# A change to a kernel

A Trainium2 kernel in raw Bass. Each change is traced through the code before it is run; then its result is given, and at the end why.

## The inputs

From the reference program:

~~~python
D_MODEL = 1024
BATCH = 1
SEQ = 2048
DEPTH = 1
DEC_BATCH = 8
DEC_SEQ = 16
PAST_LEN = 4096
CHUNK = 64
HEAD_DIM = 64
SWA_HEADS = 8
SWA_KV_HEADS = 2
SWA_GROUP = SWA_HEADS // SWA_KV_HEADS
WINDOW = 128
WIN_CHUNKS = WINDOW // CHUNK
SWA_WIDTH = SWA_HEADS * HEAD_DIM
SWA_KV_WIDTH = SWA_KV_HEADS * HEAD_DIM
SB_HEADS = 8
SB_WIDTH = SB_HEADS * HEAD_DIM
SB_BLOCK = 128
MEM_TOKENS = 256
MEM_HEADS = 4
MEM_HEAD_DIM = 128
MEM_WIDTH = MEM_HEADS * MEM_HEAD_DIM
N_BRANCH = 3
ROPE_THETA = 10000.0
EPS = 1e-6
IN_SIZES = (SWA_WIDTH, SWA_KV_WIDTH, SWA_KV_WIDTH, SWA_WIDTH,
            SB_WIDTH, SB_WIDTH, SB_WIDTH, SB_WIDTH,
            MEM_WIDTH, MEM_WIDTH, N_BRANCH * D_MODEL)
IN_WIDTH = 2 * SWA_WIDTH + 2 * SWA_KV_WIDTH + 4 * SB_WIDTH + 2 * MEM_WIDTH + N_BRANCH * D_MODEL
kernel_name = 'hybrid_swa_sink_stickbreak_memxattn_step'
_drawn_inputs = setup_inputs
def setup_inputs(seed: int = 0) -> dict:
    key = jax.random.key(seed)
    ks = jax.random.split(key, 24)
    f32 = jnp.float32
    def nrm(k, shape, scale):
        return jax.random.normal(k, shape, f32) * scale
    swa_rows = min(WINDOW, PAST_LEN)
    return {
        'x_prompt': nrm(ks[0], (BATCH, SEQ, D_MODEL), 1.0),
        'x_sample': nrm(ks[1], (DEC_BATCH, DEC_SEQ, D_MODEL), 1.0),
        'mem_prompt': nrm(ks[2], (BATCH, MEM_TOKENS, D_MODEL), 1.0),
        'cache_swa_k': nrm(ks[3], (DEPTH, DEC_BATCH, swa_rows, SWA_KV_HEADS, HEAD_DIM), 1.0),
        'cache_swa_v': nrm(ks[4], (DEPTH, DEC_BATCH, swa_rows, SWA_KV_HEADS, HEAD_DIM), 1.0),
        'cache_sb_k': nrm(ks[5], (DEPTH, DEC_BATCH, PAST_LEN, SB_HEADS, HEAD_DIM), 1.0),
        'cache_sb_v': nrm(ks[6], (DEPTH, DEC_BATCH, PAST_LEN, SB_HEADS, HEAD_DIM), 1.0),
        'cache_mem_k': nrm(ks[7], (DEPTH, DEC_BATCH, MEM_TOKENS, MEM_HEADS, MEM_HEAD_DIM), 1.0),
        'cache_mem_v': nrm(ks[8], (DEPTH, DEC_BATCH, MEM_TOKENS, MEM_HEADS, MEM_HEAD_DIM), 1.0),
        'g_norm': 1.0 + nrm(ks[9], (DEPTH, D_MODEL), 0.02),
        'w_in': nrm(ks[10], (DEPTH, D_MODEL, IN_WIDTH), D_MODEL ** -0.5),
        'swa_sinks': nrm(ks[11], (DEPTH, SWA_HEADS), 0.5),
        'g_mem': 1.0 + nrm(ks[12], (DEPTH, D_MODEL), 0.02),
        'w_mem_kv': nrm(ks[13], (DEPTH, D_MODEL, 2 * MEM_WIDTH), D_MODEL ** -0.5),
        'w_br_a': nrm(ks[14], (DEPTH, SWA_WIDTH, D_MODEL), SWA_WIDTH ** -0.5),
        'w_br_b': nrm(ks[15], (DEPTH, SB_WIDTH, D_MODEL), SB_WIDTH ** -0.5),
        'w_br_c': nrm(ks[16], (DEPTH, MEM_WIDTH, D_MODEL), MEM_WIDTH ** -0.5),
        'w_out': nrm(ks[17], (DEPTH, D_MODEL, D_MODEL), D_MODEL ** -0.5),
        'g_final': 1.0 + nrm(ks[18], (D_MODEL,), 0.02),
    }
def setup_inputs(seed=0):
    import zlib
    import numpy as np
    out = dict(_drawn_inputs(seed))
    spreads = {}
    factors = {'g_norm': 2.819, 'swa_sinks': 64.0, 'g_mem': 2.9, 'g_final': 8.4}
    for name, (base, spread) in spreads.items():
        noise = np.random.default_rng([zlib.crc32(name.encode()), seed]).standard_normal(out[name].shape)
        drawn = base * np.exp(spread * noise) if base else spread * noise
        out[name] = __import__('jax').numpy.asarray(drawn.astype(out[name].dtype))
    for name, factor in factors.items():
        out[name] = (out[name] * factor).astype(out[name].dtype)
    return out
~~~

## The kernel

This version passes the check below. Parts that the changes do not touch are left out, as marked.

~~~python
import concourse.bass as bass
from concourse import mybir
from contextlib import ExitStack
F32 = mybir.dt.float32
F32R = mybir.dt.float32r
BF16 = mybir.dt.bfloat16
ACT = mybir.ActivationFunctionType
ALU = mybir.AluOpType
AX = mybir.AxisListType
P = 128
D = 1024
KC = D // P
SEQ = 2048
DB, DT = 8, 16
# ... lines 15 to 17 left out
MEM = 256
# ... lines 19 to 25 left out
QA, KA, VA, GA, QB, KB, VB, GB, QC, GC, GM = 0, 4, 5, 6, 10, 14, 18, 22, 26, 30, 34
GROUPS = [(0, 512), (512, 512), (1024, 512), (1536, 384), (1920, 256)]
class Bank:
    def __init__(self, nc, stack, tag):
        self.nc, self.stack, self.tag, self.sems = nc, stack, tag, []
# ... lines 31 to 33 left out
    def sb(self, name, shape, dtype=F32):
        return self.stack.enter_context(self.nc.sbuf_tensor(f"{self.tag}_{name}", shape, dtype))
    def ps(self, name, shape=(P, 512), dtype=F32):
        return self.stack.enter_context(self.nc.psum_tensor(f"{self.tag}_{name}", list(shape), dtype))
    def sem(self, name):
        self.sems.append(self.nc.alloc_semaphore(f"{self.tag}_{name}"))
        return self.sems[-1]
def f32(ap):
    return ap.bitcast(F32)
def wait(eng, sem, count):
    if not isinstance(count, int) or count > 0:
        eng.wait_ge(sem, count)
def phase_normalize(nc, block, d, hid, ident, w_raw, w_hi, w_lo):
    tiles = [("m", 0), ("m", 1)] + [("x", t) for t in range(NT + 1)]
    LAST = len(tiles) - 1
# ... lines 49 to 51 left out
    with ExitStack() as stack:
        m = Bank(nc, stack, "nrm")
        hid_m = [m.sb(f"hidden_mem_{n}", [P, KC, MEM], F32R) for n in ("hi", "lo")]
# ... lines 55 to 68 left out
        squared, rooted, inverted, scaled, turned, hi_done, lo_done = (m.sem(x) for x in (
            "squared", "rooted", "inverted", "scaled", "turned", "hi_done", "lo_done"))
        w_loaded = [m.sem(f"w_loaded{u}") for u in (0, 1)]
        w_hi_done, w_lo_done = m.sem("w_hi_done"), m.sem("w_lo_done")
# ... lines 73 to 217 left out
        return m, dict(turned=turned, scaled=scaled, lo_done=lo_done, w_lo_done=w_lo_done, kv_summed=kv_summed, kv_out=kv_out,
                       rows_copied=rows_copied, tiles=len(tiles), chunks=NMC)
# ... lines 220 to 226 stand in the diff
    Z, R, ZR, YC, TB = 4, 4, 3, 2, 3
# ... lines 228 to 234 left out
        c, (first, width) = chunks[n // G][0], GROUPS[n % G]
# ... lines 236 to 261 left out
        w_loaded = [m.sem(f"w_loaded{u}") for u in (0, 1)]
        w_hi_done, w_lo_done = m.sem("w_hi_done"), m.sem("w_lo_done")
        summed, emptied, turned, rows_copied = (m.sem(x) for x in ("summed", "emptied", "turned", "rows_copied"))
        cos_done, sin_done, rope_done = (m.sem(x) for x in ("cos_done", "sin_done", "rope_done"))
        z_stored = [m.sem(f"z_stored{s}") for s in range(Z)]
# ... lines 267 to 271 left out
        hid_stored = m.sem("hid_stored")
# ... lines 273 to 275 left out
            sp.wait_ge(nrm["turned"], nrm["tiles"])
# ... lines 277 to 336 left out
            act.wait_ge(nrm["turned"], nrm["tiles"])
# ... lines 338 to 459 left out
    order, done, n = [], 0, 0
# ... lines 461 to 467 left out
def phase_stick(nc, block, d, ident, hid_last, w_raw, w_hi, w_lo, places, prj, prj_bank):
# ... lines 469 to 473 left out
    N = len(units)
    def width(n):
        _, kind, a, b = units[n]
# ... lines 477 to 482 left out
    kblocks = [n for n in decodes if units[n][3] != NEW]
# ... lines 484 to 501 stand in the diff
    def shares():
        weight = [(4 + width(n) // P if units[n][1] == "p" else 4 if n in news else 5) for n in range(N)] + [6] * LAG_O
        cost = [3 * (w + 32) for _, _, _, w in gpieces]
        per = KC * sum(cost[LEAD:-KEEP]) / sum(weight)
# ... lines 506 to 518 left out
    share, rest_of_gates = shares()
    ends_in = {seg[0]: s for s, seg in enumerate(share) if seg and seg[2] == KC}
    ended_at = {s: p for p, s in ends_in.items()}
# ... lines 522 to 525 left out
    with ExitStack() as stack:
# ... lines 527 to 530 left out
        early, q_split = places[0:2], places[2:4]
        k_split = [early, [m.sb(f"k_{x}1", [P, SEQ], F32R) for x in ("hi", "lo")]]
# ... lines 533 to 540 left out
        a_t = [m.sb(f"a_t{i}", [P, 2, 512]) for i in (0, 1)]
# ... lines 542 to 546 left out
        od = m.sb("od", [P, P])
        g_out = m.sb("g_out", [P, 512])
# ... lines 549 to 552 left out
        mask_loaded, masks, zeroed, ones_set = (m.sem(x) for x in ("mask_loaded", "masks", "zeroed", "ones_set"))
        kq_loaded = [m.sem(f"kq_loaded{g}") for g in range(4)]
        v_loaded, early_loaded = m.sem("v_loaded"), m.sem("early_loaded")
        gate_loaded = [m.sem(f"gate_loaded{i}") for i in (0, 1)]
        u_stored = [m.sem(f"u_stored{i}") for i in (0, 1)]
# ... lines 558 to 562 left out
        z_done, sig_done, left_done, a_done = (m.sem(x) for x in ("z_done", "sig_done", "left_done", "a_done"))
        a_turned, a_copied = ([m.sem(f"{x}{i}") for i in (0, 1)] for x in ("a_turned", "a_copied"))
        o_added, o_taken, gated = (m.sem(x) for x in ("o_added", "o_taken", "gated"))
# ... lines 566 to 572 stand in the diff
            beta[n] = betas[x % 4]
        for x, n in enumerate(news):
            beta[n] = beta_new[x % 2]
        def beta_before(n):
            ring, size = (news, 2) if n in news else (wide, 4)
            x = ring.index(n) - size
# ... lines 579 to 588 stand in the diff
            return slice(first, first + w)
        @block.sync
        def _(sp):
# ... lines 592 to 615 left out
            def load_new(r, a):
# ... lines 617 to 621 left out
                for hp in (0, 1):
                    sp.dma_start(qd[a][HD * hp:HD * hp + HD, :, DT * hp:DT * hp + DT],
# ... lines 624 to 632 stand in the diff
                queries = f32(early[0][:, :]).rearrange("p (c n) -> p c n", c=8)
                for kv in (0, 1):
# ... lines 635 to 640 stand in the diff
# ... lines 641 to 645 left out
            for sem, count in prj["rows_stored"]:
                sp.wait_ge(sem, count)
# ... lines 648 to 654 stand in the diff
# ... lines 655 to 663 left out
# ... lines 664 to 669 stand in the diff
# ... lines 670 to 686 left out
        def _(pe):
            def gates(p, k0, k1):
                v, c, off, w = gpieces[p]
                x = GC_N * v + c
                if k0 == 0:
                    if x < 2:
                        pe.wait_ge(prj["w_lo_done"], prj["chunks"] - 1 + x)
                    wait(pe, w_lo_done, x - 1)
                    if p >= 1 and bank_before(p) >= 0:
                        pe.wait_ge(g_emptied, bank_before(p) + 1)
# ... lines 697 to 703 stand in the diff
                    last = pe.matmul(out, w_lo[x % 2][:, k, :], hi, start=False, stop=k == KC - 1)
                if k1 == KC:
                    last.then_inc(g_summed, 1)
# ... lines 707 to 807 left out
            for s in range(N + LAG_O):
# ... lines 809 to 814 left out
                if 0 <= s - LAG_T < N:
# ... lines 816 to 830 stand in the diff
                wait(act, w_loaded, 16 * (x - 2))
                act.wait_ge(g_summed, w_last[x - 2] + 1)
                act.activation(w_hi[x % 2][:, :, :], w_raw[:, :, :], ACT.Copy).then_inc(w_hi_done, 1)
            def after_piece(p):
# ... lines 835 to 846 stand in the diff
# ... lines 847 to 853 left out
            def copy_k(n):
# ... lines 855 to 859 left out
# ... lines 860 to 867 stand in the diff
                if s - 1 in ended_at:
                    after_piece(ended_at[s - 1])
                if s < N:
# ... lines 871 to 880 stand in the diff
            for a in (0, 1):
                dve.memset(qd[a][:, :, :], 0.0).then_inc(zeroed, 1)
# ... lines 883 to 935 left out
            def copy_k(n):
# ... lines 937 to 939 left out
                for c in (0, 2):
                    dve.wait_ge(kd_turned, 4 * i + c + 1)
# ... lines 942 to 947 stand in the diff
                    dve.wait_ge(a_turned[p], n + 1 if p == 0 else with_two(n))
                    dve.tensor_copy(a_t[n % 2][0:keys, p, 0:cols], turn_bank[0:keys, p, 0:cols]).then_inc(a_copied[p], 1)
            for s in range(N + LAG_O):
# ... lines 951 to 954 left out
                if 0 <= s - LAG_T < N:
# ... lines 956 to 972 stand in the diff
            def after_piece(p):
                store_gates(p)
                if p in w_last and w_last.index(p) + 2 < WN:
                    pool.wait_ge(g_summed, p + 1)
                    rest_w(w_last.index(p) + 2)
# ... lines 978 to 1004 left out
            for s in range(N + LAG_O + 1):
                if s - 1 in ended_at:
                    after_piece(ended_at[s - 1])
                if s < N:
# ... lines 1009 to 1023 stand in the diff
              35: ("on", 0, 0), 38: ("n", 1, 0), 44: ("on", 1, 0)}
# ... lines 1025 to 1027 left out
    N = len(units)
    at = {u: n for n, u in enumerate(units)}
    soft = [n for n in range(N) if units[n][0] in ("w", "m", "s", "n")]
# ... lines 1031 to 1038 left out
    zT, qk = d["zT"], d["qkT"]
# ... lines 1040 to 1043 left out
    with ExitStack() as stack:
        m = Bank(nc, stack, "att")
        wk, wv = m.sb("wk", [P, DB, P]), m.sb("wv", [P, DB, P])
# ... lines 1047 to 1065 stand in the diff
        top, neg_top, sink_gap, sink_exp, total, inverse = ([m.sb(f"{x}{i}", [P, 4]) for i in (0, 1)] for x in (
# ... lines 1067 to 1074 stand in the diff
        masks_loaded, sinks_loaded = m.sem("masks_loaded"), m.sem("sinks_loaded")
# ... lines 1076 to 1080 left out
        masks, negs, zeroed, wq_done = m.sem("masks"), m.sem("negs"), m.sem("zeroed"), m.sem("wq_done")
        k_hi_done, k_lo_done, q_hi_done, q_lo_done = (m.sem(x) for x in ("k_hi_done", "k_lo_done", "q_hi_done", "q_lo_done"))
        scored, topped, negated, gapped, exped = (m.sem(x) for x in ("scored", "topped", "negated", "gapped", "exped"))
        wholed, totaled, normed, turned, added = (m.sem(x) for x in ("wholed", "totaled", "normed", "turned", "added"))
        act_copied, dve_copied = m.sem("act_copied"), m.sem("dve_copied")
        taken = [m.sem(f"taken{i}") for i in (0, 1)]
        wk_loaded, wq_loaded, mq_loaded, sg_loaded, od_loaded = (m.sem(x) for x in (
            "wk_loaded", "wq_loaded", "mq_loaded", "sg_loaded", "od_loaded"))
# ... lines 1089 to 1094 stand in the diff
            elif n in by_dve:
                eng.wait_ge(dve_copied, upto(n, by_dve))
# ... lines 1097 to 1101 left out
        @block.sync
        def _(sp):
# ... lines 1104 to 1109 stand in the diff
                    for hp in (0, 1):
# ... lines 1111 to 1128 left out
            def load_s_values(b):
                if b >= 4:
# ... lines 1131 to 1137 stand in the diff
            sp.dma_start(sinks[:, :], d["swa_sinks"][0, :].partition_broadcast(P)).then_inc(sinks_loaded, 16)
            sp.dma_start(f32(mk_lo[:, :, :]), d["mT"][0:4, :, :].rearrange("c p n -> p c n")).then_inc(mk_loaded, 16)
# ... lines 1140 to 1185 left out
        def _(pe):
# ... lines 1187 to 1308 left out
            for sem, count in stk["a_copied"]:
                pe.wait_ge(sem, count)
            pe.wait_ge(*stk["o_taken"])
# ... lines 1312 to 1317 stand in the diff
                    turn(s - LAG_T)
# ... lines 1319 to 1321 left out
        def _(act):
# ... lines 1323 to 1342 left out
            def copy_t(n):
# ... lines 1344 to 1350 left out
                else:
                    act.activation(prob_t[x % 2][:, :, :], t_bank[:, :, :], ACT.Copy).then_inc(act_copied, 1)
# ... lines 1353 to 1364 stand in the diff
                tok = slice(512 * x, 512 * x + 512)
# ... lines 1366 to 1449 left out
            dve.tensor_scalar(neg_sinks[:, :].rearrange("p (x v j) -> p x v j", x=2, v=2), sinks[:, :].rearrange("p (v x j) -> p x v j", x=2, v=2),
# ... lines 1451 to 1461 stand in the diff
                    leave(s - LAG_T)
# ... lines 1463 to 1468 left out
                if s == at["tw", 0, 0]:
                    dve.wait_ge(wq_loaded, 16 * 12)
                    dve.tensor_copy(wq_b[:, :, :, :], wq[:, :, :].rearrange("p h (b t) -> p b h t", t=DT)).then_inc(wq_done, 1)
                    dve.tensor_scalar(neg_sink[:, :], sink[:, :], -1.0, None, ALU.mult).then_inc(negs, 1)
# ... lines 1473 to 1478 stand in the diff
                part = (slice(None), slice(None), slice(T % 2 * P, T % 2 * P + P))
# ... lines 1480 to 1487 left out
            def store(p):
                tok = slice(256 * p, 256 * p + 256)
                for bank, last in ((0, ("w", 2 * p + 1, 1)), (1, ("m", 2 * p + 1, 0))):
                    pool.wait_ge(taken[bank], upto(at[last], ends[bank]))
# ... lines 1492 to 1497 stand in the diff
                    store(units[s - LAG_O - 1][1] // 2)
                if s in soft:
                    normalise(s)
            pool.wait_ge(taken[0], upto(at["s", 1, 0], ends[0]))
# ... lines 1502 to 1511 stand in the diff
    N, A = len(order), 4
    late = order.index(8)
    zT = d["zT"]
    gates = zT[GM:GM + 24, :, :].rearrange("(i c) p n -> c p i n", c=KC)
# ... lines 1516 to 1520 left out
    def count(g, c, i):
        return 24 * g + 3 * c + i + 1
    with ExitStack() as stack:
        m = Bank(nc, stack, "out")
        w_raw = [m.sb(f"w_raw{i}", [P, 12, P]) for i in (0, 1)]
        u_raw, u_hi = m.sb("u_raw", [P, 12, 512]), m.sb("u_hi", [P, 12, 512], F32R)
# ... lines 1527 to 1537 stand in the diff
        mean_sq, root, rstd = ([m.sb(f"{n}{i}", [P, 1]) for i in (0, 1)] for n in ("mean_sq", "root", "rstd"))
        bank = [[m.ps(f"y{s}{i}") for i in range(3)] for s in (0, 1)]
        f_bank = [[m.ps(f"f{i}") for i in (0, 1)], bank[0][0:2]]
        w_loaded = [m.sem(f"w_loaded{i}") for i in (0, 1)]
        w_hi_done, w_first_done, w_lo_done = (m.sem(n) for n in ("w_hi_done", "w_first_done", "w_lo_done"))
        u_loaded = [m.sem(f"u_loaded{i}") for i in range(3)]
        u_hi_done, u_lo_done = m.sem("u_hi_done"), m.sem("u_lo_done")
        g_loaded = [m.sem(f"g_loaded{i}") for i in (0, 1)]
        summed, gated, half_merged, merged_done = (m.sem(n) for n in ("summed", "gated", "half_merged", "merged_done"))
# ... lines 1547 to 1553 left out
# ... lines 1554 to 1559 stand in the diff
                cols = slice(c * P, c * P + P)
                if c == 2:
                    sp.wait_ge(w_first_done, 1)
                wait(sp, w_lo_done, c - 2)
                for kv in (0, 1):
                    sp.dma_start(w_raw[c % 2][HD * kv:HD * kv + HD, 0:4, :], w_a[kv, :, :, cols]).then_inc(w_loaded[c % 2], 16)
                sp.dma_start(w_raw[c % 2][:, 4:8, :], w_b[:, :, cols]).then_inc(w_loaded[c % 2], 16)
                sp.dma_start(w_raw[c % 2][:, 8:12, :], w_c[:, :, cols]).then_inc(w_loaded[c % 2], 16)
# ... lines 1568 to 1587 left out
            def load_u(g):
                first, width = GROUP[g]
                for i in range(3):
                    if g:
# ... lines 1592 to 1604 stand in the diff
# ... lines 1605 to 1628 left out
            for n in range(2, N):
                load_x(n)
                if n + A - 2 < N:
# ... lines 1632 to 1640 stand in the diff
                act.activation(w_out(w_hi, c), w_raw[c % 2][:, 0:KC, :], ACT.Copy).then_inc(wo_hi_done, 1)
# ... lines 1642 to 1644 left out
            def square(n):
# ... lines 1646 to 1649 left out
# ... lines 1650 to 1667 stand in the diff
# ... lines 1668 to 1674 left out
        @block.vector
        def _(dve):
            dve.memset(eps[:, :], EPS).then_inc(eps_set, 1)
            def weights(c):
                if c == 4:
                    for sem, n in att["all_stored"]:
                        dve.wait_ge(sem, n)
                dve.wait_ge(w_hi_done, c + 1)
                dve.tensor_tensor(w_lo[:, c, :, :], w_raw[c % 2][:, :, :], f32(w_hi[:, c, :, :]), ALU.subtract).then_inc(w_lo_done, 1)
# ... lines 1684 to 1689 left out
            def finish(n):
# ... lines 1691 to 1700 left out
# ... lines 1701 to 1717 stand in the diff
                    dve.wait_ge(g_loaded[s], 16 * (4 * g + c // 2) + 16)
                    for i in range(3):
                        dve.wait_ge(summed, count(g, c, i))
# ... lines 1721 to 1727 stand in the diff
            for n in range(1, A - 1):
                rest_a(n)
            for n in range(N):
                if n + A - 1 < N:
                    rest_a(n + A - 1)
# ... lines 1733 to 1740 stand in the diff
# ... lines 1741 to 1757 left out
        def _(pe):
# ... lines 1759 to 1780 left out
            for n in range(N):
# ... lines 1782 to 1786 left out
                for half in (0, 1):
                    blocks = slice(4 * half, 4 * half + 4)
                    out = f_bank[u][half][:, :]
                    for k in range(KC):
                        if n == 0 and half == 0:
                            pe.wait_ge(wo_lo_done, k + 1)
                        hi, lo = (w_out(w, k)[:, blocks, :] for w in (w_hi, w_lo))
                        pe.matmul(out, a_hi[slot][:, k, :], hi, start=k == 0, stop=False)
# ... lines 1795 to 1801 stand in the diff
    scratch("zT", [NCH, P, TOK])
# ... lines 1803 to 1810 left out
    with ExitStack() as top:
        block = top.enter_context(nc.Block())
        def hidden(stack, g, width):
            return [stack.enter_context(nc.sbuf_tensor(f"hidden{g}_{n}", [P, KC, width], F32R)) for n in ("hi", "lo")]
        def weights(stack, name, dtype=F32):
            return stack.enter_context(nc.sbuf_tensor(name, [P, KC, P], dtype))
        first = hidden(top, 0, 512)
        places = [h[:, 4 * i:4 * i + 4, :].rearrange("p k n -> p (k n)") for h in first for i in (0, 1)]
        ident = top.enter_context(nc.sbuf_tensor("ident", [P, P], F32))
        with ExitStack() as stack:
# ... lines 1821 to 1823 left out
            with ExitStack() as front:
                hid = [first, hidden(front, 1, 512), hidden(front, 2, 512), last]
                w_raw.append(weights(front, "w_raw1"))
# ... lines 1827 to 1834 stand in the diff
# ... lines 1835 to 1845 left out
    window, chunk = np.zeros((P, 2, 2 * P)), np.zeros((P, P))
# ... lines 1847 to 1879 left out
~~~

## The check

Each version is built for the chip and then run in the instruction-level simulator with its race detector on. The run must end, and the outputs must be finite and agree with the reference within bounds. A version can fail by a data race, a semaphore race, a deadlock, NaN or inf, wrong values, a read of memory that it has not written, or a refusal by the build. The simulator fills memory that was never written with NaN and refuses most reads of bytes that still belong to an earlier tile.

## Change 1, to the kernel above

~~~diff
--- before.py
+++ after.py
@@ -220,7 +220,7 @@
 def phase_project(nc, block, d, hid, ident, w_raw, w_hi, w_lo, nrm, nrm_bank):
     chunks = ([(c, "rope") for c in range(QA, QA + 4)] + [(KA, "rope"), (VA, "rows")] + [(c, "split") for c in range(QB, QB + 4)]
               + [(c, "both") for c in range(KB, KB + 4)] + [(c, "rows") for c in range(VB, VB + 4)]
-              + [(c, "copy") for c in range(QC, QC + 4)] + [(c, "silu") for g in (GA, GB, GC) for c in range(g, g + 4)])
+              + [(c, "silu") for g in (GA, GB, GC) for c in range(g, g + 4)])
     N, G = len(chunks), len(GROUPS)
     pieces = [(i, g) for i in range(N) for g in range(G)]
     kind = [chunks[i][1] for i, _ in pieces]
@@ -484,18 +484,21 @@
     wide = [n for n in range(N) if n not in news]
     pieces = [1 if n in news else 2 for n in range(N)]
     last_prompt = [max(n for n in prompts if units[n][0] == r) for r in range(ROUNDS)]
+    FIRST = last_prompt[-1] + 2
+    last_piece = {}
     last_of_batch = {n: units[n][0:3:2] for n in decodes if units[n][3] == 0}
     last_of_tile = {n: units[n][0:3:2] for n in prompts if units[n][3] == 0}
     def with_two(n):
         return sum(p == 2 for p in pieces[:n + 1])
     def opens(n):
         return units[n][3] == (NEW if units[n][1] == "d" else units[n][2] // 4)
-    GC_N = 24
+    filler = list(range(GM, GM + 24)) + list(range(QC, QC + 4))
+    GC_N = len(filler)
     token_groups = [3, 0, 1, 2]
     parts = {3: [(0, 384), (384, 256)], 0: [(0, 512)], 1: [(0, 512)], 2: [(0, 512)]}
     gpieces = [(v, c, off, w) for v, g in enumerate(token_groups) for c in range(GC_N) for off, w in parts[g]]
     GN = len(gpieces)
-    LEAD, KEEP = 6, 2
+    LEAD, KEEP = 6, 1
     w_last = [max(p for p in range(GN) if gpieces[p][0:2] == (v, c)) for v in range(4) for c in range(GC_N)]
     WN = len(w_last)
     turn_over = [w_last[GC_N * v + GC_N - 1] for v in range(3)]
@@ -566,7 +569,8 @@
         od_stored = m.sem("od_stored")
         w_loaded, w_hi_done, w_lo_done = m.sem("w_loaded"), m.sem("w_hi_done"), m.sem("w_lo_done")
         g_summed, g_emptied, g_stored = m.sem("g_summed"), m.sem("g_emptied"), m.sem("g_stored")
-        slab_loaded = [m.sem(f"slab_loaded{k}") for k in range(KC)]
+        lead_stored = [m.sem(f"lead_stored{i}") for i in range(4)]
+        slab_loaded = [m.sem(f"slab_loaded{k}") for k in range(KC // 2)]
         first_hi_done, first_lo_done = [m.sem(f"first_{x}_hi_done") for x in "kq"], m.sem("first_lo_done")
         beta = [None] * N
         for x, n in enumerate(wide):
@@ -579,10 +583,17 @@
             return ring[x] if x >= 0 else None
         def bank_of(p):
             return (g_bank, o_bank, turn_bank[:, 0, :], turn_bank[:, 1, :])[p % 4 if p < LEAD else 0]
+        def out_of(p):
+            return a_t[p % 2][:, p // 2 % 2, :] if p < LEAD else g_out
         def bank_before(p):
             return p - 4 if p < LEAD else max(q for q in range(p) if q >= LEAD or q % 4 == 0)
         def first_tile(place):
             return place[:, :].rearrange("p (c n) -> p c n", c=8)[:, :, 0:P]
+        def leads_stored(eng):
+            for i in range(4):
+                eng.wait_ge(lead_stored[i], 16 * len(range(i, LEAD, 4)))
+        def piece_stored(eng, p):
+            eng.wait_ge(g_stored, 16 * (p - LEAD + 1))
         def tokens(p):
             v, _, off, w = gpieces[p]
             first = 512 * token_groups[v] + off
@@ -624,9 +635,15 @@
                                  d["zT"][QB:QB + 4, HD * hp:HD * hp + HD, first:first + DT].rearrange("c p n -> p c n")).then_inc(qd_loaded[a], 16)
                 sp.dma_start(kn[a][:, :, :], d["zT"][KB:KB + 4, :, first:first + DT].rearrange("c p n -> p c n")).then_inc(qd_loaded[a], 16)
             def load_w(x):
-                c = GM + x % GC_N
+                c = filler[x % GC_N]
                 wait(sp, w_lo_done, x - 2)
                 sp.dma_start(w_raw[:, :, :], w_in[:, :, c * P:c * P + P]).then_inc(w_loaded, 16)
+            def load_hidden(v):
+                sp.wait_ge(g_summed, turn_over[v - 1] + 1)
+                for k in range(0, KC, 2):
+                    for h in (0, 1):
+                        sp.dma_start(f32(hid_last[h][:, k:k + 2, 0:512]),
+                                     d["hid"][h, token_groups[v], k:k + 2, :, :].rearrange("k p n -> p k n")).then_inc(slab_loaded[k // 2], 16)
             def load_early():
                 sp.wait_ge(z_done, last_prompt[ROUNDS - 2] + 1)
                 sp.dma_start(f32(early[1][:, :]), d["qkT"][4, :, 0:SEQ]).then_inc(early_loaded, 16)
@@ -635,6 +652,8 @@
                     for hp in (0, 1):
                         sp.dma_start(queries[HD * kv:HD * kv + HD, hp:4:2, :],
                                      d["qkT"][2 * kv:2 * kv + 2, HD * hp:HD * hp + HD, 0:256].rearrange("c p n -> p c n")).then_inc(early_loaded, 16)
+                leads_stored(sp)
+                piece_stored(sp, max(p for p in range(GN) if token_groups[gpieces[p][0]] == 0))
                 sp.dma_start(queries[:, 4:8, :], d["zT"][QC:QC + 4, :, 0:256].rearrange("c p n -> p c n")).then_inc(early_loaded, 16)
             for sem, count in prj["halves_stored"] + prj["rope_stored"]:
                 sp.wait_ge(sem, count)
@@ -648,7 +667,7 @@
             sp.wait_ge(prj["summed"], prj["pieces"] - 3)
             load_v_rows(0)
             load_kq(0, 1)
-            for sem, count in prj["z_stored"]:
+            for sem, count in prj["z_stored"] + prj["hid_stored"]:
                 sp.wait_ge(sem, count)
             load_new(0, 0)
             load_gate(0)
@@ -664,6 +683,8 @@
             for x in range(5, 3 + sum(p < LEAD for p in w_last)):
                 load_w(x)
             for s in range(N + LAG_O):
+                if s - 1 in ended_at and ended_at[s - 1] in turn_over:
+                    load_hidden(turn_over.index(ended_at[s - 1]) + 1)
                 if s - 1 in ended_at and ended_at[s - 1] in w_last and w_last.index(ended_at[s - 1]) + 3 < WN:
                     load_w(w_last.index(ended_at[s - 1]) + 3)
                 if s < N:
@@ -697,7 +718,7 @@
                 out = bank_of(p)[:, 0:w]
                 for k in range(k0, k1):
                     if v and c == 0:
-                        pe.wait_ge(slab_loaded[k], 32 * v)
+                        pe.wait_ge(slab_loaded[k // 2], 32 * v)
                     hi, lo = (h[:, k, off:off + w] for h in hid_last)
                     pe.matmul(out, w_hi[x % 2][:, k, :], hi, start=k == 0, stop=False)
                     pe.matmul(out, w_hi[x % 2][:, k, :], lo, start=False, stop=False)
@@ -816,15 +837,17 @@
                     turn_a(s - LAG_T)
                 turn_k(s + 1, 1)
                 gates_part(s, 1)
-            for p, k0, k1 in rest_of_gates:
-                gates(p, k0, k1)
+            last_piece["tensor"] = gates
         @block.scalar
         def _(act):
             def empty(p):
                 w = gpieces[p][3]
                 act.wait_ge(g_summed, p + 1)
-                wait(act, g_stored, 16 * p)
-                act.activation(g_out[:, 0:w], bank_of(p)[:, 0:w], ACT.Sigmoid).then_inc(g_emptied, 1)
+                if p < LEAD:
+                    wait(act, lead_stored[p % 4], 16 * (p // 4))
+                else:
+                    wait(act, g_stored, 16 * (p - LEAD))
+                act.activation(out_of(p)[:, 0:w], bank_of(p)[:, 0:w], ACT.Sigmoid if gpieces[p][1] < 24 else ACT.Copy).then_inc(g_emptied, 1)
             def round_w(x):
                 if x == 2:
                     act.wait_ge(prj["w_loaded"], prj["raw_loaded"])
@@ -835,12 +858,6 @@
                 empty(p)
                 if p in w_last and w_last.index(p) + 2 < WN:
                     round_w(w_last.index(p) + 2)
-                if p in turn_over:
-                    load_hidden(turn_over.index(p) + 1)
-            def load_hidden(v):
-                for k in range(KC):
-                    for h in (0, 1):
-                        act.dma_start(f32(hid_last[h][:, k, 0:512]), d["hid"][h, token_groups[v], k, :, :]).then_inc(slab_loaded[k], 16)
             def sigmoids(n):
                 w, heads = width(n), 2 if units[n][1] == "p" else 1
                 act.wait_ge(z_done, n + 1)
@@ -860,8 +877,7 @@
                 for c in (1, 3):
                     act.wait_ge(kd_turned, 4 * i + c + 1)
                     act.activation(kd_t[:, c, :], z[n % 2][:, 1, :], ACT.Copy).then_inc(kd_copied[1], 1)
-            for sem, count in prj["hid_stored"]:
-                act.wait_ge(sem, count)
+            act.wait_ge(prj["w_lo_done"], prj["chunks"])
             for p in range(LEAD):
                 after_piece(p)
             for s in range(N + LAG_O + 1):
@@ -871,10 +887,10 @@
                     sigmoids(s)
                 if s + 1 in kblocks:
                     copy_k(s + 1)
-            act.wait_ge(early_loaded, 16 * 6)
-            act.activation(q_split[0][:, 0:512], f32(early[1][:, 0:512]), ACT.Copy).then_inc(first_hi_done[0], 1)
-            for p, _, _ in rest_of_gates:
-                after_piece(p)
+                if s == FIRST:
+                    act.wait_ge(early_loaded, 16 * 6)
+                    act.activation(q_split[0][:, 0:512], f32(early[1][:, 0:512]), ACT.Copy).then_inc(first_hi_done[0], 1)
+            last_piece["scalar"] = after_piece
         @block.vector
         def _(dve):
             dve.wait_ge(prj["summed"], prj["pieces"])
@@ -942,6 +958,8 @@
                     dve.tensor_copy(kd_t[:, c, :], z[n % 2][:, 0, :]).then_inc(kd_copied[0], 1)
             def copy_a(n):
                 w, prompt = width(n), units[n][1] == "p"
+                if n == 0:
+                    leads_stored(dve)
                 wait(dve, o_added, n - 1)
                 keys, cols = (DT, P) if w == DT else (P, w if prompt else w // 2)
                 for p in range(pieces[n]):
@@ -956,17 +974,20 @@
                     copy_a(s - LAG_T)
                 if s < N:
                     scans(s)
-            first_k, first_q, first_q_hi = early[1][:, 0:512], first_tile(early[0]), first_tile(q_split[1])
-            dve.wait_ge(first_hi_done[0], 1)
-            dve.tensor_tensor(first_k, f32(first_k), f32(q_split[0][:, 0:512]), ALU.subtract).then_inc(first_lo_done, 1)
-            dve.wait_ge(first_hi_done[1], 1)
-            dve.tensor_tensor(first_q, f32(first_q), f32(first_q_hi), ALU.subtract).then_inc(first_lo_done, 1)
+                if s == FIRST + 1:
+                    first_k = early[1][:, 0:512]
+                    dve.wait_ge(first_hi_done[0], 1)
+                    dve.tensor_tensor(first_k, f32(first_k), f32(q_split[0][:, 0:512]), ALU.subtract).then_inc(first_lo_done, 1)
+                if s == FIRST + 2:
+                    first_q, first_q_hi = first_tile(early[0]), first_tile(q_split[1])
+                    dve.wait_ge(first_hi_done[1], 1)
+                    dve.tensor_tensor(first_q, f32(first_q), f32(first_q_hi), ALU.subtract).then_inc(first_lo_done, 1)
         @block.gpsimd
         def _(pool):
             def store_gates(p):
                 c, w = gpieces[p][1], gpieces[p][3]
                 pool.wait_ge(g_emptied, p + 1)
-                pool.dma_start(d["zT"][GM + c, :, tokens(p)], g_out[:, 0:w]).then_inc(g_stored, 16)
+                pool.dma_start(d["zT"][filler[c], :, tokens(p)], out_of(p)[:, 0:w]).then_inc(lead_stored[p % 4] if p < LEAD else g_stored, 16)
             def rest_w(x):
                 pool.wait_ge(w_hi_done, x - 1)
                 pool.tensor_tensor(w_lo[x % 2][:, :, :], w_raw[:, :, :], f32(w_hi[x % 2][:, :, :]), ALU.subtract).then_inc(w_lo_done, 1)
@@ -1009,15 +1030,16 @@
                     multiply(s)
                 if 0 <= s - LAG_O < N:
                     store(s - LAG_O)
-            pool.wait_ge(early_loaded, 16 * 6)
-            pool.wait_ge(z_done, last_prompt[-1] + 1)
-            pool.tensor_copy(first_tile(q_split[1]), f32(first_tile(early[0]))).then_inc(first_hi_done[1], 1)
-            for p, _, _ in rest_of_gates:
-                after_piece(p)
+                if s == FIRST:
+                    pool.wait_ge(early_loaded, 16 * 6)
+                    pool.wait_ge(z_done, last_prompt[-1] + 1)
+                    pool.tensor_copy(first_tile(q_split[1]), f32(first_tile(early[0]))).then_inc(first_hi_done[1], 1)
+            last_piece["gpsimd"] = after_piece
         return m, dict(o_taken=(o_taken, N), g_summed=(g_summed, GN), g_emptied=(g_emptied, GN), a_copied=[(a_copied[0], N), (a_copied[1], with_two(N - 1))],
-                       sig_done=(sig_done, N), first_lo_done=(first_lo_done, 2), g_stored=(g_stored, 16 * GN), od_stored=(od_stored, 16 * 8),
+                       sig_done=(sig_done, N), first_lo_done=(first_lo_done, 2), tail=last_piece, last=(GN - 1, 0, KC),
+                       queries_stored=[(g_stored, 16 * (turn_over[2] - LEAD + 1))], g_stored=[(g_stored, 16 * (GN - LEAD))], od_stored=(od_stored, 16 * 8),
                        u_stored=[(u_stored[i], 16 * 8) for i in (0, 1)])
-def phase_attend(nc, block, d, ident, places, stk):
+def phase_attend(nc, block, d, ident, places, stk, output):
     tiles = [u for T in range(NT) for u in (("w", T, 0), ("w", T, 1), ("m", T, 0))]
     sample = {6: ("tw", 0, 0), 8: ("tm", 0, 0), 12: ("s", 0, 0), 14: ("tm", 1, 0), 16: ("tm", 2, 0), 18: ("s", 1, 0), 20: ("tm", 3, 0),
               22: ("od", 0, 0), 25: ("n", 0, 0), 27: ("tm", 4, 0), 29: ("tm", 5, 0), 31: ("tm", 6, 0), 33: ("tm", 7, 0),
@@ -1047,19 +1069,21 @@
         wk_t = m.sb("wk_t", [P, DB, P])
         wk_new, wv_new = m.sb("wk_new", [P, SMP]), m.sb("wv_new", [DT, DB, P])
         wq, wq_b = m.sb("wq", [P, 8, SMP]), m.sb("wq_b", [P, DB, 8, DT])
+        od = m.sb("od", [P, DB, P])
+        s_mk = [m.sb(f"s_mk{i}", [P, 2, 512]) for i in (0, 1)]
+        s_mk_t = [m.sb(f"s_mk_t{i}", [P, 4, MEM]) for i in range(4)]
+        o_rows = m.sb("o_rows", [P, 4, P])
         mq = m.sb("mq", [P, 4, SMP + DT])
-        s_mk = [m.sb(f"s_mk{i}", [P, 2, 512]) for i in (0, 1)]
         s_mv = [m.sb(f"s_mv{i}", [P, 2, 512]) for i in range(4)]
-        s_mk_t = [m.sb(f"s_mk_t{i}", [P, 4, MEM]) for i in range(4)]
-        od = m.sb("od", [P, DB, P])
-        o_rows = m.sb("o_rows", [P, 4, P])
+        mask, chunk = m.sb("mask", [P, 2, 512], F32R), m.sb("chunk", [P, P], F32R)
+        mask_raw, chunk_raw = m.sb("mask_raw", [P, 2, 256]), m.sb("chunk_raw", [P, P])
+        mk_hi, mk_lo = m.sb("mk_hi", [P, 4, MEM], F32R), m.sb("mk_lo", [P, 4, MEM], F32R)
         k_hi, k_lo = places[2], places[1]
         v_rows = m.sb("v_rows", [P, NT, P])
         mv = m.sb("mv", [P, 2, 512])
-        prob = [m.sb(f"prob{i}", [P, 4, 256]) for i in range(4)]
         q_hi = [places[3][:, :].rearrange("p (c n) -> p c n", c=8), m.sb("q_hi1", [P, 8, 256], F32R)]
         q_lo = [places[0][:, :].rearrange("p (c n) -> p c n", c=8), m.sb("q_lo1", [P, 8, 256], F32R)]
-        mk_hi, mk_lo = m.sb("mk_hi", [P, 4, MEM], F32R), m.sb("mk_lo", [P, 4, MEM], F32R)
+        prob = [m.sb(f"prob{i}", [P, 4, 256]) for i in range(4)]
         prob_t = [m.sb(f"prob_t{i}", [P, 2, 512]) for i in (0, 1)]
         sinks, neg_sinks = m.sb("sinks", [P, 8]), m.sb("neg_sinks", [P, 8])
         sink, neg_sink = m.sb("sink", [P, 1]), m.sb("neg_sink", [P, 1])
@@ -1067,8 +1091,6 @@
             "top", "neg_top", "sink_gap", "sink_exp", "total", "inverse"))
         gate = [m.sb(f"gate{i}", [P, 8, 256]) for i in (0, 1)]
         s_gate = m.sb("s_gate", [P, 12, SMP])
-        mask, chunk = m.sb("mask", [P, 2, 512], F32R), m.sb("chunk", [P, P], F32R)
-        mask_raw, chunk_raw = m.sb("mask_raw", [P, 2, 256]), m.sb("chunk_raw", [P, P])
         s_bank = [m.ps(f"s{i}", [P, 4, 256]) for i in (0, 1)]
         t_bank = m.ps("t_bank", [P, 2, 512])
         o_bank = [m.ps(f"o{i}") for i in (0, 1)]
@@ -1089,6 +1111,7 @@
         smk_loaded = [m.sem(f"smk_loaded{i}") for i in (0, 1)]
         smv_loaded = [m.sem(f"smv_loaded{i}") for i in range(4)]
         s_stored = m.sem("s_stored")
+        stack.close()
         def copied(eng, n):
             if n in by_act:
                 eng.wait_ge(act_copied, upto(n, by_act))
@@ -1104,6 +1127,9 @@
             def load_q(p):
                 if p >= 2:
                     sp.wait_ge(scored, upto(at["m", 2 * p - 3, 0], soft))
+                if p == 4:
+                    for sem, count in stk["g_stored"]:
+                        sp.wait_ge(sem, count)
                 tok = slice(256 * p, 256 * p + 256)
                 dst = q_lo[p % 2]
                 for kv in (0, 1):
@@ -1131,7 +1157,7 @@
                     sp.wait_ge(added, upto(at["n", 0, 0], soft))
                 sp.dma_start(s_mv[b % 4][:, :, :], d["cache_mem_v"][0, b].rearrange("(i p) h e -> p i (h e)", p=P)).then_inc(smv_loaded[b % 4], 16)
             sp.wait_ge(*stk["o_taken"])
-            for sem, count in stk["u_stored"]:
+            for sem, count in stk["u_stored"] + stk["queries_stored"]:
                 sp.wait_ge(sem, count)
             sp.dma_start(chunk_raw[:, :], d["c_chunk"]).then_inc(masks_loaded, 16)
             sp.dma_start(mask_raw[:, :, :], d["c_window"]).then_inc(masks_loaded, 16)
@@ -1312,6 +1338,8 @@
             for s in range(N + LAG_O):
                 if s == LAG_O:
                     pe.wait_ge(*stk["g_emptied"])
+                if s == 2:
+                    stk["tail"]["tensor"](*stk["last"])
                 if s in soft:
                     scores(s)
                 if 0 <= s - LAG_T < N:
@@ -1353,12 +1381,16 @@
             act.wait_ge(mk_loaded, 16)
             act.activation(mk_hi[:, :, :], f32(mk_lo[:, :, :]), ACT.Copy).then_inc(k_hi_done, 1)
             for s in range(N + LAG_O):
+                if s == 2:
+                    stk["tail"]["scalar"](stk["last"][0])
                 if s - LAG_T in by_act:
                     copy_t(s - LAG_T)
                 if s in k_split_at:
                     round_k(k_split_at[s])
                 if s in soft:
                     exps(s)
+                if s >= N - 3:
+                    output["scalar"](act, s - N + 3)
         @block.vector
         def _(dve):
             def rest_k(x):
@@ -1451,11 +1483,12 @@
                               -1.0, None, ALU.mult).then_inc(negs, 1)
             dve.wait_ge(k_hi_done, 1)
             dve.tensor_tensor(mk_lo[:, :, :], f32(mk_lo[:, :, :]), f32(mk_hi[:, :, :]), ALU.subtract).then_inc(k_lo_done, 1)
-            dve.wait_ge(*stk["g_summed"])
-            dve.memset(wq[:, :, :], 0.0).then_inc(zeroed, 1)
-            dve.memset(mq[:, :, :], 0.0).then_inc(zeroed, 1)
             dve.wait_ge(negs, 1)
             for s in range(N + LAG_O):
+                if s == 2:
+                    dve.wait_ge(*stk["g_summed"])
+                    dve.memset(wq[:, :, :], 0.0).then_inc(zeroed, 1)
+                    dve.memset(mq[:, :, :], 0.0).then_inc(zeroed, 1)
                 if s in soft:
                     tops(s)
                 if s - LAG_T in by_dve:
@@ -1473,6 +1506,8 @@
                     dve.wait_ge(negs, 2)
                 if s - LAG_O in ends[0] or s - LAG_O in ends[1]:
                     take(s - LAG_O)
+                if s >= N:
+                    output["vector"](dve, s - N)
         @block.gpsimd
         def _(pool):
             def round_q(T):
@@ -1492,6 +1527,10 @@
                     pool.dma_start(d["uT"][8 * bank:8 * bank + 4, :, tok].rearrange("c p n -> p c n"),
                                    gate[p % 2][:, 4 * bank:4 * bank + 4, :]).then_inc(stored[p % 2], 16)
             for s in range(N + LAG_O + 1):
+                if s == 2:
+                    stk["tail"]["gpsimd"](stk["last"][0])
+                if s == N:
+                    output["gpsimd"](pool)
                 if s in round_at:
                     round_q(round_at[s])
                 if s - LAG_O - 1 in [at["m", 2 * p + 1, 0] for p in range(PAIRS)]:
@@ -1502,10 +1541,10 @@
             pool.wait_ge(dve_copied, len(by_dve))
             for c in (0, 4, 8):
                 pool.dma_start(d["uT"][c:c + 4, :, SEQ:TOK].rearrange("c p n -> p c n"), s_gate[:, c:c + 4, :]).then_inc(s_stored, 16)
-        return m, dict(sample_turned=(turned, at["on", 1, 0] + 1), exped=(exped, len(soft)),
+        return m, dict(first_dead=(turned, at["tm", DB - 1, 0] + 1), exped=(exped, len(soft)),
                        copied=[(act_copied, len(by_act)), (dve_copied, len(by_dve))], taken=[(taken[i], len(ends[i])) for i in (0, 1)],
                        stored=stored, all_stored=[(stored[i], 16 * PAIRS) for i in (0, 1)] + [(s_stored, 48)])
-def phase_output(nc, block, d, places, stk, att):
+def phase_output(nc, block, d, ident, hidden0, places, stk):
     GROUP = [(0, 512), (512, 512), (1536, 320), (1856, 320), (1024, 512)]
     LAST = len(GROUP) - 1
     order = list(range(8)) + list(range(12, NT + 1)) + list(range(8, 12))
@@ -1527,11 +1566,11 @@
         w_hi, w_lo = (m.sb(f"w_{n}", [P, KC, 12, P], F32R) for n in ("hi", "lo"))
         gate = [m.sb(f"gate{i}", [P, 3, 512]) for i in (0, 1)]
         merged = [m.sb(f"merged{i}", [P, 512]) for i in (0, 1)]
-        u_lo = [places[k // 8][:, k % 8, :] for k in range(12)]
+        u_lo = [hidden0[k // 8][:, k % 8, :] for k in range(12)]
         def tile_place(u, j):
             return u[:, 2 * j:2 * j + 2, :].rearrange("p a (b n) -> p (a b) n", b=4)
-        a_hi = [tile_place(places[1], 2)] + [tile_place(u_hi, j) for j in range(1, A)]
-        a_lo = [tile_place(places[1], 3)] + [tile_place(places[0], j) for j in range(1, A)]
+        a_hi = [tile_place(hidden0[1], 2)] + [tile_place(u_hi, j) for j in range(1, A)]
+        a_lo = [tile_place(hidden0[1], 3)] + [tile_place(hidden0[0], j) for j in range(1, A)]
         wide = [u_raw[:, 2 * j:2 * j + 2, :].rearrange("p a n -> p (a n)") for j in range(6)]
         x, y, g_row, squares = wide[0:2], wide[2:4], wide[4], wide[5]
         eps = m.sb("eps", [P, 1])
@@ -1554,6 +1593,35 @@
         y_stored = [m.sem(f"y_stored{i}") for i in (0, 1)]
         def w_out(w, c):
             return w[:, c, 0:KC, :]
+        def round_weights(act, c):
+            act.wait_ge(w_loaded[c % 2], 64 * (c // 2) + 64)
+            act.activation(w_hi[:, c, :, :], w_raw[c % 2][:, :, :], ACT.Copy).then_inc(w_hi_done, 1)
+        def round_u(act, g, k):
+            width = GROUP[g][1]
+            if k % 4 == 0:
+                act.wait_ge(u_loaded[k // 4], 16 * g + 16)
+                if g:
+                    act.wait_ge(summed, count(g - 1, KC - 1, k // 4))
+            act.activation(u_hi[:, k, 0:width], u_raw[:, k, 0:width], ACT.Copy).then_inc(u_hi_done, 1)
+        def rest_u(dve, g, k):
+            width = GROUP[g][1]
+            dve.wait_ge(u_hi_done, 12 * g + k + 1)
+            dve.tensor_tensor(u_lo[k][:, 0:width], u_raw[:, k, 0:width], f32(u_hi[:, k, 0:width]), ALU.subtract).then_inc(u_lo_done, 1)
+        def ahead_act(act, x):
+            if x == 0:
+                round_weights(act, 0)
+            if x in (1, 2):
+                round_u(act, 0, 2 * x - 2)
+                round_u(act, 0, 2 * x - 1)
+        def ahead_dve(dve, x):
+            if x in (1, 2):
+                rest_u(dve, 0, 2 * x - 2)
+                rest_u(dve, 0, 2 * x - 1)
+        def ahead_pool(pool):
+            pool.wait_ge(w_hi_done, 1)
+            pool.tensor_tensor(w_lo[:, 0, :, :], w_raw[0][:, :, :], f32(w_hi[:, 0, :, :]), ALU.subtract).then_inc(w_first_done, 1)
+        stack.close()
+        att_bank, att = phase_attend(nc, block, d, ident, places, stk, dict(scalar=ahead_act, vector=ahead_dve, gpsimd=ahead_pool))
         @block.sync
         def _(sp):
             def weights(c):
@@ -1592,13 +1660,12 @@
                         sp.wait_ge(u_lo_done, 12 * g - 8 + 4 * i)
                     sp.dma_start(u_raw[:, 4 * i:4 * i + 4, 0:width],
                                  d["uT"][4 * i:4 * i + 4, :, first:first + width].rearrange("c p n -> p c n")).then_inc(u_loaded[i], 16)
-            sp.wait_ge(*att["sample_turned"])
+            sp.wait_ge(*att["first_dead"])
             weights(0)
             for sem in att["stored"]:
                 sp.wait_ge(sem, 32)
             load_u(0)
             weights(1)
-            sp.wait_ge(*stk["g_stored"])
             for g, (first, width) in enumerate(GROUP):
                 tok = slice(first, first + width)
                 for c in range(KC):
@@ -1632,9 +1699,6 @@
                     load_a(n + A - 2)
         @block.scalar
         def _(act):
-            def weights(c):
-                act.wait_ge(w_loaded[c % 2], 64 * (c // 2) + 64)
-                act.activation(w_hi[:, c, :, :], w_raw[c % 2][:, :, :], ACT.Copy).then_inc(w_hi_done, 1)
             def out_weights(c):
                 act.wait_ge(wo_loaded[c % 2], 16 * (c // 2) + 16)
                 act.wait_ge(summed, count(LAST, c, 2))
@@ -1650,18 +1714,15 @@
                 act.activation(squares, y[u], ACT.Square, accum_out=mean_sq[u][:, :]).then_inc(squared, 1)
                 act.wait_ge(squared, n + 1)
                 act.activation(root[u][:, :], mean_sq[u][:, :], ACT.Sqrt, scale=1.0 / D, bias=eps[:, :]).then_inc(rooted, 1)
-            for g, (first, width) in enumerate(GROUP):
-                if g == 0:
-                    weights(0)
+            for k in range(4, 12):
+                if k == 8:
+                    round_weights(act, 1)
+                round_u(act, 0, k)
+            for c in range(2, KC):
+                round_weights(act, c)
+            for g in range(1, LAST + 1):
                 for k in range(12):
-                    if k % 4 == 0:
-                        act.wait_ge(u_loaded[k // 4], 16 * g + 16)
-                        if g:
-                            act.wait_ge(summed, count(g - 1, KC - 1, k // 4))
-                    act.activation(u_hi[:, k, 0:width], u_raw[:, k, 0:width], ACT.Copy).then_inc(u_hi_done, 1)
-                if g == 0:
-                    for c in range(1, KC):
-                        weights(c)
+                    round_u(act, g, k)
             round_a(0)
             for c in range(KC):
                 out_weights(c)
@@ -1701,17 +1762,14 @@
                 dve.reciprocal(rstd[u][:, :], root[u][:, :]).then_inc(inverted, 1)
                 dve.wait_ge(inverted, n + 1)
                 dve.scalar_tensor_tensor(y[u], y[u], rstd[u][:, :], g_row, ALU.mult, ALU.mult).then_inc(normed, 1)
-            def rest_u(g, i):
-                width = GROUP[g][1]
-                for k in range(4 * i, 4 * i + 4):
-                    dve.wait_ge(u_hi_done, 12 * g + k + 1)
-                    dve.tensor_tensor(u_lo[k][:, 0:width], u_raw[:, k, 0:width], f32(u_hi[:, k, 0:width]), ALU.subtract).then_inc(u_lo_done, 1)
-            for i in range(3):
-                rest_u(0, i)
+            for k in range(4, 12):
+                if k == 8:
+                    weights(1)
+                rest_u(dve, 0, k)
             for g, (first, width) in enumerate(GROUP):
                 for c in range(KC):
                     s = c % 2
-                    if g == 0 and c + 1 < KC:
+                    if g == 0 and 1 <= c < KC - 1:
                         weights(c + 1)
                     if g == LAST and c == 3:
                         rest_a(0)
@@ -1721,7 +1779,8 @@
                         tile = gate[s][:, i, 0:width]
                         dve.tensor_tensor(tile, bank[s][i][:, 0:width], tile, ALU.mult).then_inc(gated, 1)
                         if c == KC - 1 and g < LAST:
-                            rest_u(g + 1, i)
+                            for k in range(4 * i, 4 * i + 4):
+                                rest_u(dve, g + 1, k)
                     if g == LAST:
                         out_weights(c)
             dve.wait_ge(row_loaded, 16)
@@ -1733,8 +1792,6 @@
                 finish(n)
         @block.gpsimd
         def _(pool):
-            pool.wait_ge(w_hi_done, 1)
-            pool.tensor_tensor(w_lo[:, 0, :, :], w_raw[0][:, :, :], f32(w_hi[:, 0, :, :]), ALU.subtract).then_inc(w_first_done, 1)
             for g, (first, width) in enumerate(GROUP):
                 for c in range(KC):
                     s = c % 2
@@ -1795,7 +1852,7 @@
                         pe.matmul(out, a_hi[slot][:, k, :], lo, start=False, stop=False)
                         last = pe.matmul(out, a_lo[slot][:, k, :], hi, start=False, stop=k == KC - 1)
                 last.then_inc(f_summed, 1)
-        return m
+        return att_bank, m
 def build(nc, d):
     def scratch(name, shape, dtype=F32):
         d[name] = nc.dram_tensor(f"scratch_{name}", shape, dtype, kind="Internal").ap()
@@ -1827,8 +1884,7 @@
                 nrm_bank, nrm = phase_normalize(nc, block, d, hid, ident, w_raw, w_hi, w_lo)
                 prj_bank, prj = phase_project(nc, block, d, hid, ident, w_raw, w_hi, w_lo, nrm, nrm_bank)
             stk_bank, stk = phase_stick(nc, block, d, ident, last, w_raw[0], w_hi, w_lo, places, prj, prj_bank)
-        att_bank, att = phase_attend(nc, block, d, ident, places, stk)
-        out_bank = phase_output(nc, block, d, first, stk, att)
+        att_bank, out_bank = phase_output(nc, block, d, ident, first, places, stk)
     for bank in (stk_bank, att_bank, out_bank):
         bank.clear()
     nc.all_engine_barrier()
~~~

### Trace

1. Hunks in order.
- `phase_project`: four QC "copy" chunks dropped; 30 chunks remain.
- `phase_stick`: `FIRST`, `last_piece`, `filler` (24 gates + 4 QC), `GC_N` 28, `KEEP` 1.
- New `lead_stored[4]`; `slab_loaded` 4 semaphores; `out_of` stages lead pieces in `a_t`.
- SP: `load_w` via `filler`; `load_hidden` moved from ACT; `load_early` waits for stores; `hid_stored` wait moved.
- PE: `slab_loaded[k // 2]`; last piece deferred.
- ACT: `empty` with new waits; the `hid_stored` wait replaced by `prj["w_lo_done"]`; first split moved to `s == FIRST`.
- DVE: `leads_stored` at `n == 0`; subtractions at `FIRST + 1`, `FIRST + 2`.
- Pool: stores on `lead_stored`/`g_stored`; copy at `FIRST`; returned counts changed.
- `phase_attend`: SBUF order changed, `stack.close()`, `load_q(4)` wait, tail at `s == 2`, memsets moved, `output` hooks.
- `phase_output`: helpers hoisted, attend called inside, `first_dead`, `g_stored` wait removed, loops reordered.
- `build`: one call.

2. Piece numbers. Group 3 has two parts: 56 pieces, p 0..55. Groups 0, 1, 2 give 56..83, 84..111, 112..139. GN = 140, WN = 112, `turn_over` = [55, 83, 111]. Leads p 0..5 are c 0..2. Token group 2 (tokens 1024..1535) comes last; piece 139 is QC+3 for it.

3. Lead staging. `out_of` gives p0 `a_t[0][:,0]`, p1 `a_t[1][:,0]`, p2 `a_t[0][:,1]`, p3 `a_t[1][:,1]`; p4 and p5 reuse the places of p0 and p1. `wait(act, lead_stored[p % 4], 16 * (p // 4))` is 16 for p4 and p5, met only by the store of p0 and p1. `leads_stored` waits 32, 32, 16, 16, the full counts, before `copy_a(0)` writes `a_t`. For `g_out`: p6 waits 0 and is its first writer; p7 waits 16; p139 waits 16·133, all stores 6..138. One store is in flight at a time, since each needs `g_emptied` of an `empty` that waited for the previous store.

4. Did the old `g_stored` chain also guard the first ACT write? The old destination was `g_out`; the new one is `a_t`, which aliases memory of the project phase. The added `act.wait_ge(prj["w_lo_done"], prj["chunks"])` suggests it overlays `w_raw1`. The allocation lines are left out, so the overlay cannot be formed.

5. `load_hidden`. For v = 1 it waits `g_summed` 56, every piece reading `hid_last` for group 3. Four k-pairs, two DMAs each, give 32 per call per semaphore; PE waits `32 * v`. Call v+1 waits for `g_summed` of pieces that already passed `32 * v`, so the value is unambiguous. The DRAM side `k p n -> p k n` is rearranged on the source. `hid_stored` is waited on SP before the loop. Which engine emits the matching `load_w` after it? SP, in the same trip, with `w_lo_done` wait unchanged.

6. `load_early`. It waits for piece 83: `g_stored` 16·78, covering QC of tokens 0..511, which the `zT[QC:QC + 4, :, 0:256]` load reads. Can this block? It already waits `z_done` of the next-to-last round; piece 83 lies about 60 % through the shares. Its place in SP's loop is left out. Piece 83 needs only loads tied to earlier pieces.

7. The moves to `FIRST`. ACT writes `q_split[0][:, 0:512]` at `s = last_prompt[-1] + 2`. Does PE still read it? `sigmoids(last_prompt[-1])` ran earlier on ACT behind `act.wait_ge(z_done, n + 1)`, so the last prompt's score matmuls are complete. Pool waits that count itself. The DVE hooks need `FIRST + 2 < N + LAG_O`; `units` is left out. If the last round ends in decodes the hooks fire.

8. Deferred piece 139. `gates(139, 0, KC)` runs in attend's PE stream at `s == 2`: x = 111, waits `w_lo_done` 110 and `g_emptied` 139. `rest_w(111)` comes from `after_piece` of `w_last[109]` = 137, inside the stick loop. In PE's loop `if s == LAG_O: pe.wait_ge(*stk["g_emptied"])` (140) stands before the tail. With `LAG_O` equal to 2 or less this deadlocks; its value is left out. ACT's `empty(139)` at `s == 2` follows `exps(0)`, `exps(1)`, which need scores issued before the tail, so no cycle shows there. `g_bank` aliases an attend bank; scores at s 0, 1 ran before the old tail's emptying was awaited in the passing code too only up to `LAG_O`, and that wait remains.

9. SBUF still read by the tail's matmuls: `hid_last`, `w_hi[1]`, `w_lo[1]`, freed at build time, so attend and output tensors overlay them. The memsets of `wq`, `mq` wait `g_summed` 140 at `s == 2`. `mq` has moved later in the order, and `od`, `s_mk`, `s_mk_t` take its range; their first writers are in left-out lines. Do `chunk_raw`, `mask_raw`, `mk_lo`, loaded after only `o_taken`, `u_stored`, `queries_stored`, overlay `hid_last` or `g_out`? After `stack.close()` attend starts at the base after `ident`. Bytes per partition before `mask`: wk, wv, wk_t 12288; wk_new 512; wv_new 4096; wq, wq_b 8192; od 4096; s_mk 8192; s_mk_t 16384; o_rows 2048; mq 2304; s_mv 16384; sum 74496. `last` is 2·8·640·4 = 40960 and three weight tiles add 12288, sum 53248. `mask` starts above that. Its relation to `g_out` depends on left-out stick allocations.

10. QC readers. `queries_stored` = 16·106 covers pieces through 111: groups 3, 0, 1, hence pairs 0..3, 6, 7 and sample queries. Pair 4 starts at token 1024 and waits 16·134, the last store. `load_q(4)` also waits scores of tile 5, issued after the tail. This wait on SP also replaces the removed `sp.wait_ge(*stk["g_stored"])` of the output stream, which follows on the same sequencer.

11. Output overlay. `first_dead` is the turn of ("tm", 7, 0), earlier than ("on", 1, 0). `w_raw` covers bytes 0..12288 = wk, wv, wk_t. `wv` is 4096..8192, inside `w_raw[0]` (0..6144) and `w_raw[1]`. Its readers are the ("s") units at 12 and 18, whose value matmuls precede the turn at slot 33 in PE order, and matmuls complete in order. `u_raw` covers 12288..36864: wk_new, wv_new, wq, wq_b, od, most of s_mk. od is used at slot 22, s_mk last by the tm 7 turn. `u_hi` covers 36864..61440: s_mk_t (to 53760), o_rows (to 55808), start of s_mv. The ahead rounds write k 0..3, bytes 36864..45056, s_mk_t only, after `exps` of ("n", 1, 0). `w_hi[:, 0]` is 61440..67584, s_mv[0..2], written at `s = N - 3`. Readers are the ("n", 1, 0) value matmuls; ("on", 1, 0) at 44 was the old guard. ACT's earlier `exps`/`copy_t` waits on later PE work cover it when slot 44 precedes N − 3.

12. Ahead DVE writes `u_lo[0..3]` = `hidden0[0][:, 0:4]` = `places[0]` = `q_lo[0]`, at s = N+1, N+2, after `tops` of the last unit waited for all scores. This needs `LAG_O` ≥ 3, consistent with step 8. Counts: `u_hi_done` 1..4 ahead, 5..12 after; `rest_u` waits k+1. `w_hi_done`: 1 ahead, 2 at k = 8, matched by DVE `weights(1)`; `w_lo_done` keeps one increment per c 1..7. `w_lo[:, 0]` at 110592 is written by Pool at `s == N` over attend tensors; which ones depends on sizes partly unprinted. `load_u(0)` waits `stored` 32, from pairs long finished.

13. Weighing. No printed line gives a certain fault. Possible ones are overlay races, then a deadlock if `LAG_O` ≤ 2. The riskiest new access is the early write of `w_raw` over `wv`, closed by `sp.wait_ge(*att["first_dead"])`; the Pool write of `w_lo[:, 0]` comes next. The forecast is a pass, with a data race the main alternative.

Verdict before the run: it passes the check (chance of passing: 57 in 100).

### Result

The version failed with a data race.

~~~text
RaceCondition: Single-core race (core 0)
WRITE(out_gate0) without proper synchronization with prior op WRITE(att_gate1) that updates att_g_loaded1 to 320, but this WRITE only waited on att_g_loaded1 >= 240. Both are SDMA packets (numbered per (queue, engine) ring, over the whole run, in the order their producers registered them): prior is packets on HWDGE queue of SP (qSPDynamicHW) engines 0,1,2,3,4,5,6,7,8,9,10,11,12,13,14,15 (#579 on engine 0); current is packets on HWDGE queue of SP (qSPDynamicHW) engines 0,1,2,3,4,5,6,7,8,9,10,11,12,13,14,15 (#591 on engine 0): same ring (engine 0), but no packet from #579 up to (not including) # [cut]
Prior Instruction I-26577 :  SP DMACopy out=[dt.float32@att_gate1_set+1024:[[2048, 128], [256, 4], [1, 256]]] in=[dt.float32@scratch_zT_set+8357632:[[2176, 128], [278528, 4], [1, 256]]] queue=qSPDynamicHW mode=Copy oob_is_err=True cce_op=AluOpType.bypass single_packet=False ant_dge_precooked=True  update:S[att_g_loaded1]+=16
Current Instruction I-29998 :  SP DMACopy out=[dt.float32@out_gate0_set:[[1536, 128], [512, 3], [1, 512]]] in=[dt.float32@scratch_zT_set+9469952:[[2176, 128], [2228224, 3], [1, 512]]] queue=qSPDynamicHW mode=Copy oob_is_err=True cce_op=AluOpType.bypass single_packet=False ant_dge_precooked=True  update:S[out_g_loaded0]+=16
Prior Instruction Traceback:
  File 
~~~

## Trying a fix

SP's first output gate load, into `out_gate0`, is not ordered after the last `att_gate1` load, which raises `att_g_loaded1` to 320; only 240 was waited on. Recounted, `gate` of the output starts at byte 12288 + 49152 + 98304 = 159744. The reorder put the mask tensors, 7168 bytes, ahead of the attend gates: `prob_t` now ends at 143104, so after at least 264 bytes of small tensors and 16384 of gates, `att_gate1` ends past 159744. `s_gate` follows, under both output gates. SP waits only for `stored` 32, pairs 0 and 1. A repair can make SP wait for every store from these tiles. `att["all_stored"]` covers both gates and `s_gate`. Waiting there keeps the new order, on which other overlays depend.

~~~diff
--- before.py
+++ after.py
@@ -1667,4 +1667,6 @@
             load_u(0)
             weights(1)
+            for sem, count_stored in att["all_stored"]:
+                sp.wait_ge(sem, count_stored)
             for g, (first, width) in enumerate(GROUP):
                 tok = slice(first, first + width)
~~~

Each store reads its tile after the gate product that consumed the load, so its completion orders load, product and store before either output gate write. The new waits are 128, 128 and 48. No cycle shows: `weights(0)` and `load_u(0)`, on which the hooks ahead depend, and `weights(1)` are issued first, and the stores need nothing later from SP. The remaining risk is another overlay race that this message hid, in `w_lo`, `w_hi` or the tensors above; a pass is more likely. Chance of passing: 79 in 100.

The patched version passed the check.

The patched version passed, which confirms the missing order and shows no second fault; it was not run on a chip. The patch cures the fault. Its wait on `stored[0]` is more than the output gates need, since `att_gate0` ends before them, and SP issues its later loads only after all these stores. "SP waits only for `stored` 32" is too strong: `first_dead` is awaited too, but does not cover the last gate stores, and the message shows that SP was already ordered after `att_g_loaded1` at 240, so only the last 80 counts of that gate's loads were left open. That other overlays depend on the new order rests on left-out lines, and no run tested it.

## Why change 1 failed

The deciding rule is that a load into reused SBUF must be ordered after every access of the old tile. Here the old tile was loaded by SP and stored by Pool, and neither of these is ordered before SP's new load without a wait. The Trainium skill (DMA: Bandwidth & Descriptors) states that a shared queue does not order writes; only the completion semaphore does. Before the change `att_gate1` ended near 152584, under `w_lo`, where DVE's `all_stored` wait at `c == 4` protected it. A chip is exposed too (not run): either phase's gate values can be overwritten in the shared bytes.

The trace in hindsight. No step placed output's `gate` tiles. Step 11 mapped the overlay only up to `w_hi[:, 0]`. Step 12 stopped at `w_lo[:, 0]` and said that what lies there depends on sizes "partly unprinted", yet the shapes are printed and NT follows from SEQ / P, so step 9's sum could be continued from 74496.

Step 9 asked what the moved masks overlay. It did not ask what they pushed up. It also has two slips: the old range of `mq` (25088..27392) is taken by `od` alone, and `w_raw[0]` with `w_hi[x % 2]` and `w_lo[x % 2]` makes five weight tiles, not three, so the sum is 61440 (still below `mask`). Step 10 accepted a replacement for `sp.wait_ge(*stk["g_stored"])`, which holds for `zT` in DRAM, and did not check the SBUF destination of the loads behind it.

Step 11 has two more slips. Bytes 36864..45056 are not "s_mk_t only", since `s_mk[1]` ends at 37376. `u_hi` also covers `mq` (55808..58112). Step 13 named `w_raw` and `w_lo[:, 0]` as the riskiest accesses and said no printed line gives a certain fault, although the printed allocations give the overlap of the two phases' `gate` tiles.

The deadlock of step 8 was conditional on the unprinted `LAG_O`. The patched version leaves those lines alone and ran to the end, so it does not occur.

To carry over. When a change reorders the allocations of a phase whose SBUF the next phase reuses, add up both layouts to the last tensor, including unchanged tensors that merely shift. For each overlap, find what orders the old tensor's accesses before the new tensor's first write. Across engines that has to be a wait or a barrier, and for a write after an SP DMA's write a wait.
